# Transformer trunk: gated convolution, feed-forward, latent attention, feed-forward, final norm

A Trainium2 kernel in raw Bass, and a series of changes to it. Each change is traced through the code, then its result is given.

Each weight unit is loaded by DMA into a slot of `raw`; the scalar engine copies it into `wgt_hi`, the vector engine writes the remainder into `wgt_lo`, and the tensor engine forms each product from three matmuls over these halves. `make_plan` numbers the units and PSUM tiles in one global order, and the semaphores `w_hi`, `w_lo`, `w_used` and `tile_free` count along that order. In the attention phase the engines walk over eight pairs of heads: the tensor engine makes logits, transposes and weighted values, the scalar engine takes exponentials, the vector engine takes row maxima and normalises, and GPSIMD slices values and adds rope terms. All engine streams share one SBUF arena, and the tensor, scalar and vector engines share the eight PSUM banks of `ps`. The streams are ordered against each other by semaphore waits on absolute counts, most of which inside `Fori` loops are computed from the loop index.

## The inputs

The reference program's inputs, by name, type and shape:

~~~text
x: float32 [1, 512, 1024]
norm_mix_g: float32 [2, 1024]
norm_ffn_g: float32 [2, 1024]
ffn_w_gate: float32 [2, 1024, 2816]
ffn_w_up: float32 [2, 1024, 2816]
ffn_w_down: float32 [2, 2816, 1024]
final_norm_g: float32 [1024]
rel_bias: float32 [32, 16]
conv_w_in: float32 [1, 1024, 3072]
conv_w: float32 [1, 3, 1024]
conv_w_out: float32 [1, 1024, 1024]
mla_w_dq: float32 [1, 1024, 256]
mla_q_norm_g: float32 [1, 256]
mla_w_uq: float32 [1, 256, 1536]
mla_w_dkv: float32 [1, 1024, 288]
mla_kv_norm_g: float32 [1, 256]
mla_w_ukv: float32 [1, 256, 2048]
mla_w_o: float32 [1, 1024, 1024]
gmlp_w_in: float32 [0, 1024, 4096]
gmlp_ln_g: float32 [0, 2048]
gmlp_ln_b: float32 [0, 2048]
gmlp_w_s: float32 [0, 8, 128, 128]
gmlp_b_s: float32 [0, 8, 128]
gmlp_w_out: float32 [0, 2048, 1024]
swa_w_qkv: float32 [0, 1024, 1536]
swa_sinks: float32 [0, 16]
swa_w_o: float32 [0, 1024, 1024]
~~~

## The kernel

This version passes the check below. Parts that the changes do not touch are left out, as marked.

~~~python
from contextlib import ExitStack
import concourse.bass as bass
from concourse import mybir
F32 = mybir.dt.float32
F32R = mybir.dt.float32r
ACT = mybir.ActivationFunctionType
ALU = mybir.AluOpType
ds = bass.ds
P = 128
EPS = 1e-6
TILE_BANKS = 4
STAT_BANK = 7
def make_plan(n_hidden):
    shape = {
        "conv_in": (3, 8, [0, 1, 2], 3, [0, 1, 2]),
        "conv_out": (4, 2, [0, 1, 2, 3], 4, [0, 1, 2, 3]),
        "ffn0": (4, n_hidden // 2, [0, 1, 2, 3], 4, [0, 1, 2, 3]),
        "down0": (8, 4, [0, 1, 2, 3] * 2, 2, [0, 1]),
        "latent": (5, 1, [0, 1, 2, 3, 0], 5, [0, 1, 2, 3, 0]),
        "kv_up": (4, 1, [2, 3, 0, 1], 0, []),
        "q_up": (1, 8, [2], 0, []),
        "mla_out": (4, 2, [0, 1, 2, 3], 4, [0, 1, 2, 3]),
        "ffn1": (4, n_hidden // 2, [0, 1, 2, 3], 4, [0, 1, 2, 3]),
        "down1": (8, 4, [0, 1, 2, 3] * 2, 2, [0, 1]),
    }
    plan = {"shape": shape, "unit0": {}, "tile0": {"load": 0}, "home": []}
    slots, prev_unit, nth = [], [], []
    last, count = {}, {}
    banks = [t % TILE_BANKS for t in range(8)]
    for name, (ub, n, unit_slots, tb, tile_banks) in shape.items():
        plan["unit0"][name] = len(slots)
        plan["tile0"][name] = len(banks)
        for i in range(n):
            for u in range(ub):
# ... lines 35 to 53 left out
def trunk_kernel(nc, w, consts, out):
    x_dram = w["x"].rearrange("b s d -> (b s) d")
    out_dram = out.rearrange("b s d -> (b s) d")
    S, D = x_dram.shape
    F = w["ffn_w_gate"].shape[2]
    DC = D // P
    FC = F // P
    TB = S // P
    HEADS, NOPE, ROPE, VD = 16, 64, 32, 64
    QK = NOPE + ROPE
    HALF = ROPE // 2
    LORA = w["mla_w_dq"].shape[2]
    LC = LORA // P
    SCALE = float(QK) ** -0.5
    PAIRS = HEADS // 2
    PAIR_SRC = 2 * QK
# ... lines 70 to 73 left out
    DOWN = [(sum(quarter[:q]), quarter[q]) for q in range(4)]
# ... lines 75 to 80 left out
    G_ROWS = at
    L_OFF = [P * j * (j + 1) // 2 for j in range(TB)]
    L_COLS = L_OFF[-1] + TB * P
    PT_OFF = {0: 0, 1: 512, 3: 896, 2: 1024}
    with ExitStack() as ctx:
        cursor = [0]
        ARENA = 207 * 1024
        arena = ctx.enter_context(nc.sbuf_tensor("arena", [P, ARENA // 4], F32))
        base = nc.sbuf_base - ARENA
        def place(name, dims, dt, offset=None):
            size = 4
            for n in dims[1:]:
                size *= n
            size = -(-size // 32) * 32
            if offset is None:
                offset = cursor[0]
                cursor[0] += size
            assert offset + size <= ARENA
            return nc.alloc_sbuf_tensor_at(name, dims, dt, offset=base + offset), offset, offset + size
# ... lines 100 to 115 left out
        small, _, _ = place("small", [P, 64], F32)
        _, TMP, _ = place("tmp_region", [P, 5 * S + 2], F32)
        c_r, _, e = place("c_r", [P, S], F32, TMP)
        x_r, _, e = place("x_r", [P, S], F32, e)
        z, _, e = place("z", [P, S + 2], F32, e)
        cv, _, e = place("cv", [P, S], F32, e)
        y, _, e = place("y", [P, S], F32, e)
        gate_r, _, e = place("gate_r", [P, S], F32, TMP)
        up_r, _, e = place("up_r", [P, S], F32, e)
        act, _, e = place("act", [P, S], F32, e)
        h, _, e = place("h", [P, S], F32, e)
        q_T, _, e = place("q_T", [P, 2, S], F32, TMP)
        rope_s, _, e = place("rope_s", [P, S], F32, e)
        k_rope, _, e = place("k_rope", [P, S], F32, e)
        inv_lat, _, e = place("inv_lat", [P, S], F32, e)
        x_nat, _, _ = place("x_nat", [P, TB, D], F32, HID)
        gain_rows, _, _ = place("gain_rows", [P, P], F32, HL)
        LAT = DC
        FREE_HI, FREE_LO = HID + (LAT + 2 * LC) * S * 4, HL + (LAT + 2 * LC) * S * 4
        k_T, _, e = place("k_T", [QK, HEADS, S], F32, XG)
        assert e <= XG_END
        v_nat, _, e = place("v_nat", [P, TB, HEADS * VD], F32, FREE_HI)
        v_head, _, e = place("v_head", [P, 2, TB, VD], F32, e)
        mask, _, e = place("mask", [P, S], F32, e)
        assert e <= HL
        prob, _, e = place("prob", [P, 2, L_COLS], F32, FREE_LO)
        c_kv, _, e2 = place("c_kv", [P, LC, S], F32, e)
        c_q, _, e2 = place("c_q", [P, LC, S], F32, e2)
        rope, _, e2 = place("rope", [P, S], F32, e2)
        assert e2 <= HID_END
        prob_T, _, e = place("prob_T", [P, 1, L_COLS], F32, e)
# ... lines 147 to 154 left out
        ps = ctx.enter_context(nc.psum_tensor("ps", [P, 8, 512], F32))
        def sem(name):
            return ctx.enter_context(nc.semaphore(name))
# ... lines 158 to 183 left out
        def wait(eng, semaphore, value):
            if isinstance(value, int) and value <= 0:
                return
            eng.wait_ge(semaphore, value)
        def wait_apart(eng, semaphore, value):
            wait(eng, semaphore, value)
            if not isinstance(value, int):
                eng.sem_inc(passed[eng.engine], 1)
        def chunked(m):
            return m.rearrange("(c p) n -> p c n", p=P)
# ... lines 194 to 227 left out
        def load_unit(eng, name, i, u):
            v, s, prev, _ = unit_numbers(name, i, u)
            src, n, width = source(name, i, u)
            if prev is not None:
                wait_apart(eng, w_lo, prev + 1)
            dst = raw[:, s, 0:n * width].rearrange("p (c n) -> p c n", c=n)
            eng.dma_start(dst, src).then_inc(raw_in[s], 16)
        def split_parts(name, s, n, width, part):
# ... lines 236 to 246 left out
            return [(dst[:, 0:n * width], src)]
        def unit_hi(eng, name, i, u):
            v, s, prev, nth = unit_numbers(name, i, u)
            _, n, width = source(name, i, u)
            eng.wait_ge(raw_in[s], nth * 16)
            if prev is not None:
                wait(eng, w_used, prev + 1)
            for dst, src in split_parts(name, s, n, width, wgt_hi):
                ins = nc.scalar.activation(dst, src, ACT.Copy)
            ins.then_inc(w_hi, 1)
        def unit_lo(eng, name, i, u):
            v, s, prev, nth = unit_numbers(name, i, u)
            _, n, width = source(name, i, u)
            wait(eng, w_hi, v + 1)
            for (dst, src), (hi, _) in zip(split_parts(name, s, n, width, wgt_lo),
                                           split_parts(name, s, n, width, wgt_hi)):
                ins = nc.vector.tensor_tensor(dst, src, hi.bitcast(F32), ALU.subtract)
            ins.then_inc(w_lo, 1)
        def prepare(eng, make, name, i, u):
            ub, n, slots, _, _ = shape[name]
            if isinstance(i, int):
                for v in plan["after"].get(U0[name] + ub * i + u, []):
                    make(eng, *plan["home"][v])
                return
            ahead = u + len(set(slots))
            make(eng, name, i + ahead // ub, ahead % ub)
        def product(acc, wh, wl, xh, xl, first, last):
            nc.tensor.matmul(acc, wh, xh, start=first, stop=False)
            nc.tensor.matmul(acc, wh, xl, start=False, stop=False)
            return nc.tensor.matmul(acc, wl, xh, start=False, stop=last)
        def tile_wait(eng, name, i, t):
            _, _, _, tb, banks = shape[name]
            if isinstance(i, int):
                prev = plan["prev_tile"][T0[name] + tb * i + t]
                if prev is not None:
                    eng.wait_ge(tile_free, prev + 1)
            else:
                wait(eng, tile_free, i * tb + (plan["prev_tile"][T0[name] + tb + t] - tb + 1))
        def chunk_products(name, i, u, ks, ready, ready0):
            pe = nc.tensor
            v, s, _, _ = unit_numbers(name, i, u)
            if ks[0] == 0:
                tile_wait(pe, name, i, u)
                wait(pe, w_lo, v + 1)
            hi, lo = (xg_hi, xg_lo) if ready is x_lo else (hid_hi, hid_lo)
            acc = ps[:, shape[name][4][u], :]
            for k in ks:
                if isinstance(i, int) and i == 0 and u == 0:
                    pe.wait_ge(ready, ready0 + k + 1)
                col = slice(k * P, k * P + P)
                ins = product(acc, wgt_hi[:, s, col], wgt_lo[:, s, col], hi[:, k, :], lo[:, k, :],
                              k == 0, k == DC - 1)
            if ks[-1] == DC - 1:
                ins.then_inc(w_used, 1)
        early, late, every = list(range(DC - 1)), [DC - 1], list(range(DC))
        def first_two(name, ready, ready0, stat=None):
            chunk_products(name, 0, 0, early, ready, ready0)
            chunk_products(name, 0, 1, early[:2], ready, ready0)
            if stat is not None:
                statistic(sq_added, stat)
            chunk_products(name, 0, 1, early[2:], ready, ready0)
            chunk_products(name, 0, 0, late, ready, ready0)
            chunk_products(name, 0, 1, late, ready, ready0)
        stats = [0]
        def statistic(ready, count):
            pe = nc.tensor
            pe.wait_ge(ready, count)
            if stats[0]:
                pe.wait_ge(root_done, stats[0])
            stats[0] += 1
            nc.tensor.matmul(ps[:, STAT_BANK, :], ones[:, :], sq_sum[:, :], start=True, stop=True).then_inc(stat_done, 1)
        def make_root(eng, n, width):
            eng.wait_ge(stat_done, n + 1)
            if n:
                eng.wait_ge(inv_done, n)
            nc.scalar.activation(root[:, :], ps[:, STAT_BANK, :], ACT.Sqrt, scale=1.0 / width,
                                 bias=small[:, 48:49]).then_inc(root_done, 1)
        def make_inv(eng, n, to=inv):
            eng.wait_ge(root_done, n + 1)
            nc.vector.reciprocal(to[:, :], root[:, :]).then_inc(inv_done, 1)
            eng.wait_ge(inv_done, n + 1)
# ... lines 328 to 347 left out
        def latents(pool):
# ... lines 349 to 365 left out
            def v_slice(hd, par):
                wait(pool, pv_done, hd - 1)
                nc.gpsimd.tensor_copy(v_head[:, par, :, :], v_nat[:, :, ds(hd * VD, VD)]).then_inc(v_ready, 1)
            def add_rope(hd, par):
                wait(pool, q_step, 2 * hd + 2)
                nc.gpsimd.tensor_tensor(q_T[NOPE:QK, par, :], q_T[NOPE:QK, par, :], rope_s[NOPE:QK, :],
                                        ALU.add).then_inc(q_rope, 1)
            pool.wait_ge(k_rope_set, 1)
            for par in range(2):
                add_rope(par, par)
            pool.wait_ge(v_out, 2 * TB)
            def heads(i, ahead=True):
                for par in range(2):
                    hd = 2 * i + par
                    wait(pool, q_rope, hd + (2 if ahead else 0))
                    v_slice(hd, par)
                    if ahead:
                        wait(pool, v_ready, hd + 1)
                        add_rope(hd + 2, par)
            heads(0)
            with pool.Fori(1, PAIRS - 1) as i:
                heads(i)
            pool.wait_ge(q_rope, HEADS)
            heads(PAIRS - 1, ahead=False)
        @block.gpsimd
# ... lines 391 to 394 left out
            def clear_sum(n):
                if n:
                    pool.wait_ge(stat_done, stat_of[n])
                nc.gpsimd.memset(sq_sum[:, :], 0.0).then_inc(sq_zero, 1)
            def add_square(n, m, tile):
                wait(pool, tile_free, tile + 1)
                wait(pool, sq_added, m + n * DC)
                nc.gpsimd.tensor_tensor(sq[:, :], xT[:, ds(m, 1), :].rearrange("p a s -> p (a s)"),
                                        xT[:, ds(m, 1), :].rearrange("p a s -> p (a s)"), ALU.mult).then_inc(sq_new, 1)
                wait(pool, sq_new, m + (n * DC + 1))
                pool.wait_ge(sq_zero, n + 1)
                nc.gpsimd.tensor_tensor(sq_sum[:, :], sq_sum[:, :], sq[:, :], ALU.add).then_inc(sq_added, 1)
# ... lines 407 to 417 left out
        def _(sc):
            half = D // 4
            def load_gains(row, g):
                n = g.shape[0]
                sc.dma_start(gain_rows[row:row + n, :], g).then_inc(gain_in, 16)
            load_gains(rows["mix0"], w["norm_mix_g"].rearrange("l (r c) -> (l r) c", c=P))
            for c in range(1, 4, 2):
                sc.dma_start(x_nat[:, :, c * half:(c + 1) * half],
                             x_dram.rearrange("(t p) d -> p t d", p=P)[:, :, c * half:(c + 1) * half]).then_inc(x_in[c], 16)
            load_gains(rows["ffn0"], w["norm_ffn_g"].rearrange("l (r c) -> (l r) c", c=P))
            load_gains(rows["final"], w["final_norm_g"].rearrange("(r c) -> r c", c=P))
# ... lines 429 to 435 left out
            def chunk(t, m):
                return t[:, ds(m, 1), :].rearrange("p a s -> p (a s)")
            def gain_hi(m, tile, g):
                wait(sc, tile_free, tile + 1)
                nc.scalar.activation(chunk(xg_hi, m), chunk(xT, m), ACT.Copy,
                                     scale=gain[:, ds(m + rows[g], 1)]).then_inc(x_hi, 1)
# ... lines 442 to 445 left out
            def conv_body(i):
                prepare(sc, unit_hi, "conv_in", i, 0)
                prepare(sc, unit_hi, "conv_in", i, 1)
                wait(sc, y_new, i + 1)
                nc.scalar.activation(chunk(hid_hi, i), y[:, :], ACT.Copy).then_inc(y_hi, 1)
                prepare(sc, unit_hi, "conv_in", i, 2)
            with sc.Fori(0, DC - 1) as i:
                conv_body(i)
            conv_body(DC - 1)
            def out_body(name, i, g):
                for u in range(4):
                    gain_hi(4 * i + u, i * 4 + (T0[name] + u), g)
                    prepare(sc, unit_hi, name, i, u)
            out_body("conv_out", 0, "ffn0")
            out_body("conv_out", 1, "ffn0")
            def ffn(l, n_root):
                name = f"ffn{l}"
                make_root(sc, n_root, D)
                def body(i):
                    for t in range(2):
# ... lines 466 to 470 left out
                        wait(sc, h_new, n + 1)
                        nc.scalar.activation(chunk(hid_hi, 2 * i + t), h[:, :], ACT.Copy).then_inc(h_hi, 1)
                with sc.Fori(0, FC // 2 - 1) as i:
                    body(i)
                body(FC // 2 - 1)
            ffn(0, 1)
            def down0_body(i):
                for u in range(8):
                    if u % 4 == 3:
                        m = u // 4
                        gain_hi(2 * i + m, i * 2 + (T0["down0"] + m), "mix1")
                    prepare(sc, unit_hi, "down0", i, u)
            with sc.Fori(0, 3) as i:
                down0_body(i)
            down0_body(3)
            prepare(sc, unit_hi, "latent", 0, 0)
            prepare(sc, unit_hi, "latent", 0, 1)
            make_root(sc, 2, D)
            prepare(sc, unit_hi, "latent", 0, 2)
            def latent_hi(k, g):
                for c in range(LC):
                    n = LC * k + c
                    sc.wait_ge(lat_scaled, n + 1)
                    src = (c_kv, c_q)[k][:, c, :]
                    nc.scalar.activation(hid_hi[:, LAT + n, :], src, ACT.Copy,
                                         scale=gain[:, rows[g] + c:rows[g] + c + 1]).then_inc(lat_hi, 1)
            make_root(sc, 3, LORA)
            latent_hi(0, "kv_norm")
            prepare(sc, unit_hi, "latent", 0, 3)
            prepare(sc, unit_hi, "latent", 0, 4)
            def k_copy(n):
                sc.wait_ge(k_prod, n + 1)
                for par in range(2):
                    ins = nc.scalar.activation(k_T[0:NOPE, 2 * n + par, :], ps[64 * par:64 * par + NOPE, n % 4, :], ACT.Copy)
                ins.then_inc(k_out, 1)
            for n in range(4):
                k_copy(n)
            make_root(sc, 4, LORA)
            latent_hi(1, "q_norm")
            for u in range(4):
                prepare(sc, unit_hi, "kv_up", 0, u)
            for n in range(4, PAIRS):
                k_copy(n)
            def exponentials(hd, par):
                wait(sc, mx_neg, hd + 1)
                for j in range(TB):
                    blk = prob[:, par, L_OFF[j]:L_OFF[j] + (j + 1) * P]
                    ins = nc.scalar.activation(blk, blk, ACT.Exp, bias=neg_mx[:, par, j:j + 1], scale=SCALE,
                                               accum_out=sums[:, par, j:j + 1])
                ins.then_inc(exp_done, 1)
            def turned_copy(hd, par):
                wait(sc, p_turned, 3 * hd + 2)
                wait(sc, pv_done, hd - 1)
                nc.scalar.activation(prob_Ts[par][:, 0, 1024:1280], ps[:, 5, 0:256], ACT.Copy)
                wait(sc, p_turned, 3 * hd + 3)
                nc.scalar.activation(prob_Ts[par][:, 0, 512:1024], ps[:, 4, :], ACT.Copy).then_inc(pt_act, 1)
            def head_out(pair):
                wait(sc, pv_done, 2 * pair + 2)
                nc.scalar.activation(chunk(hid_hi, pair), ps[:, 6, :], ACT.Copy).then_inc(o_hi, 1)
            def q_copy(hd, par):
                wait(sc, q_prod, hd + 1)
                nc.scalar.activation(q_T[0:NOPE, par, :], ps[0:NOPE, 7, :], ACT.Copy).then_inc(q_nope, 1)
            q_copy(0, 0)
            q_copy(1, 1)
            prepare(sc, unit_hi, "q_up", 0, 0)
            def attend(i, first=False, ahead=True, prep=True):
                for par in range(2):
                    exponentials(2 * i + par, par)
                    if not (first and par == 0):
                        turned_copy(2 * i + (par - 1), 1 - par)
                    if ahead:
                        q_copy(2 * i + (2 + par), par)
                if not first:
                    head_out(i - 1)
                if prep:
                    unit_hi(sc, "q_up", i + 2, 0)
            attend(0, first=True)
            with sc.Fori(1, PAIRS - 2) as i:
                attend(i)
            attend(PAIRS - 2, prep=False)
            for v in range(U0["mla_out"], U0["mla_out"] + 4):
                unit_hi(sc, *plan["home"][v])
            attend(PAIRS - 1, ahead=False, prep=False)
            turned_copy(HEADS - 1, 1)
            head_out(PAIRS - 1)
            out_body("mla_out", 0, "ffn1")
            out_body("mla_out", 1, "ffn1")
            ffn(1, 5)
            def down1_body(i):
                for u in range(8):
                    if u % 4 == 3:
                        m = 2 * i + u // 4
                        wait(sc, tile_free, i * 2 + (T0["down1"] + u // 4 + 1))
                        wait(sc, out_turned, m - 1)
                        nc.scalar.activation(o_chunk[:, u // 4, :], chunk(xT, m), ACT.Copy,
                                             scale=gain[:, ds(m + rows["final"], 1)]).then_inc(out_scaled, 1)
                    prepare(sc, unit_hi, "down1", i, u)
# ... lines 568 to 571 left out
            sc.wait_ge(stat_done, 7)
            nc.scalar.activation(root_c, ps[:, STAT_BANK, 0:TB], ACT.Sqrt, scale=1.0 / D,
                                 bias=small[:, 48:49]).then_inc(root_done, 1)
            sc.wait_ge(inv_done, 7)
            sc.wait_ge(out_nat, DC)
            for t in range(1, TB, 2):
                nc.scalar.activation(o_nat[:, t, :], o_nat[:, t, :], ACT.Copy, scale=inv_c[:, t:t + 1]).then_inc(out_final[1], 1)
        @block.vector
        def _(ve):
            def chunk(t, m):
                return t[:, ds(m, 1), :].rearrange("p a s -> p (a s)")
            ve.wait_ge(gain_turned, 1)
            nc.vector.tensor_copy(gain[:, :], ps[:, 4, 0:G_ROWS]).then_inc(gain_ready, 1)
            ve.wait_ge(gain_ready, 1)
            unit_lo(ve, *plan["home"][0])
            unit_lo(ve, *plan["home"][1])
            def gain_lo(m, count, g):
                wait(ve, x_hi, count + 1)
                nc.vector.scalar_tensor_tensor(chunk(xg_lo, m), chunk(xT, m), gain[:, ds(m + rows[g], 1)],
                                               chunk(xg_hi, m).bitcast(F32), ALU.mult, ALU.subtract).then_inc(x_lo, 1)
            for m in range(DC + 1):
                if m < DC:
                    ve.wait_ge(x_turned, m + 1)
                    nc.vector.tensor_copy(xT[:, m, :], ps[:, m % TILE_BANKS, :]).then_inc(tile_free, 1)
                if m:
                    gain_lo(m - 1, m - 1, "mix0")
            unit_lo(ve, *plan["home"][2])
            make_inv(ve, 0)
            ve.wait_ge(z_pad, 1)
            def conv_body(i):
                unit = i * 3 + U0["conv_in"]
                step = 4 * i
                wait(ve, w_used, unit + 1)
                nc.vector.tensor_tensor(c_r[:, :], ps[:, 0, :], inv[:, :], ALU.mult).then_inc(tile_free, 1)
                prepare(ve, unit_lo, "conv_in", i, 0)
                wait(ve, w_used, unit + 2)
                nc.vector.tensor_tensor(x_r[:, :], ps[:, 1, :], inv[:, :], ALU.mult).then_inc(tile_free, 1)
                wait(ve, tile_free, i * 3 + (T0["conv_in"] + 2))
# ... lines 610 to 619 left out
                prepare(ve, unit_lo, "conv_in", i, 1)
                wait(ve, w_used, unit + 3)
                nc.vector.tensor_tensor(c_r[:, :], ps[:, 2, :], inv[:, :], ALU.mult).then_inc(tile_free, 1)
                wait(ve, tile_free, i * 3 + (T0["conv_in"] + 3))
# ... lines 624 to 632 left out
            def residual(m, bank, used):
                wait(ve, w_used, used)
                nc.vector.tensor_tensor(chunk(xT, m), ps[:, bank, :], chunk(xT, m), ALU.add).then_inc(tile_free, 1)
            def out_body(name, i, g, norm):
                for u in range(4):
                    m = 4 * i + u
                    residual(m, u, i * 4 + (U0[name] + u + 1))
                    wait(ve, tile_free, i * 4 + (T0[name] + u + 1))
                    gain_lo(m, m + norm * DC, g)
                    prepare(ve, unit_lo, name, i, u)
            out_body("conv_out", 0, "ffn0", 1)
            out_body("conv_out", 1, "ffn0", 1)
            def ffn(l, n_inv):
                name = f"ffn{l}"
                make_inv(ve, n_inv)
                def body(i):
                    for t in range(2):
                        n = 2 * i + (t + l * FC)
                        used, tile = i * 4 + (U0[name] + 2 * t), i * 4 + (T0[name] + 2 * t)
                        wait(ve, w_used, used + 1)
                        nc.vector.tensor_tensor(gate_r[:, :], ps[:, 2 * t, :], inv[:, :], ALU.mult).then_inc(tile_free, 1)
                        prepare(ve, unit_lo, name, i, 2 * t)
                        wait(ve, w_used, used + 2)
                        nc.vector.tensor_tensor(up_r[:, :], ps[:, 2 * t + 1, :], inv[:, :], ALU.mult).then_inc(tile_free, 1)
                        wait(ve, tile_free, tile + 2)
# ... lines 658 to 661 left out
                        nc.vector.tensor_tensor(chunk(hid_lo, 2 * i + t), h[:, :],
                                                chunk(hid_hi, 2 * i + t).bitcast(F32), ALU.subtract).then_inc(h_lo, 1)
                with ve.Fori(0, FC // 2 - 1) as i:
                    body(i)
                body(FC // 2 - 1)
            ffn(0, 1)
            def down0_body(i):
                for u in range(8):
                    if u % 4 == 3:
                        t = u // 4
                        m = 2 * i + t
                        residual(m, t, i * 8 + (U0["down0"] + u + 1))
                        wait(ve, tile_free, i * 2 + (T0["down0"] + t + 1))
                        gain_lo(m, m + 2 * DC, "mix1")
                    prepare(ve, unit_lo, "down0", i, u)
# ... lines 677 to 681 left out
            for c in range(LC):
                ve.wait_ge(w_used, L0 + c + 1)
                nc.vector.tensor_tensor(c_kv[:, c, :], ps[:, c, :], inv[:, :], ALU.mult).then_inc(tile_free, 1)
                prepare(ve, unit_lo, "latent", 0, c)
            ve.wait_ge(w_used, L0 + LC + 1)
            ve.wait_ge(tables_in, 32)
            nc.vector.tensor_tensor(k_rope[NOPE:QK, :], ps[NOPE:QK, 2, :], rope[NOPE:QK, :], ALU.mult).then_inc(rope_step, 1)
            nc.vector.tensor_tensor(rope_s[NOPE:QK, :], ps[QK:P, 2, :], rope[QK:P, :], ALU.mult).then_inc(tile_free, 1)
            ve.wait_ge(rope_step, 1)
            ve.wait_ge(tile_free, B0 + LC + 1)
            nc.vector.tensor_tensor(k_rope[NOPE:QK, :], k_rope[NOPE:QK, :], rope_s[NOPE:QK, :], ALU.add).then_inc(rope_step, 1)
            ve.wait_ge(rope_step, 2)
            nc.vector.tensor_tensor(k_rope[NOPE:QK, :], k_rope[NOPE:QK, :], inv[NOPE:QK, :], ALU.mult).then_inc(k_rope_done, 1)
            prepare(ve, unit_lo, "latent", 0, LC)
            def c_q_out(c):
                ve.wait_ge(w_used, L0 + LC + 2 + c)
                nc.vector.tensor_tensor(c_q[:, c, :], ps[:, (3, 0)[c], :], inv[:, :], ALU.mult).then_inc(tile_free, 1)
            def latent_lo(k, n_inv, g):
# ... lines 700 to 705 left out
                for c in range(LC):
                    n = LC * k + c
                    ve.wait_ge(lat_hi, n + 1)
                    nc.vector.scalar_tensor_tensor(hid_lo[:, LAT + n, :], c_[:, c, :],
                                                   gain[:, rows[g] + c:rows[g] + c + 1],
                                                   hid_hi[:, LAT + n, :].bitcast(F32), ALU.mult,
                                                   ALU.subtract).then_inc(lat_lo, 1)
            latent_lo(0, 3, "kv_norm")
            prepare(ve, unit_lo, "latent", 0, LC + 1)
            c_q_out(1)
            prepare(ve, unit_lo, "latent", 0, LC + 2)
            def v_copy(n):
                ve.wait_ge(v_prod, n + 1)
                nc.vector.tensor_copy(v_nat[:, n % TB, (n // TB) * 512:(n // TB + 1) * 512],
                                      ps[:, 4 + n % 3, :]).then_inc(v_out, 1)
# ... lines 721 to 725 left out
            def rope_q(hd, par):
                wait(ve, q_prod, hd + 1)
                wait(ve, q_rope, hd)
                nc.vector.tensor_tensor(rope_s[NOPE:QK, :], ps[QK:P, 7, :], rope[QK:P, :], ALU.mult).then_inc(q_step, 1)
                nc.vector.tensor_tensor(q_T[NOPE:QK, par, :], ps[NOPE:QK, 7, :], rope[NOPE:QK, :], ALU.mult).then_inc(q_step, 1)
# ... lines 731 to 736 left out
            def row_max(hd, par):
                wait(ve, p_turned, 3 * (hd - 2) + 3)
                for n, j in enumerate((3, 1, 2, 0)):
                    W = (j + 1) * P
# ... lines 741 to 746 left out
                    if n != 2:
                        ins.then_inc(s_read, 1)
                wait(ve, s_read, 3 * hd + 3)
                nc.vector.tensor_scalar(neg_mx[:, par, :], mx[:, par, :], -SCALE, None, ALU.mult).then_inc(mx_neg, 1)
            def turned_copy(hd, par):
                wait(ve, p_turned, 3 * hd + 1)
                wait(ve, pv_done, hd - 1)
                nc.vector.tensor_copy(prob_Ts[par][:, 0, 0:512], ps[:, 3, :]).then_inc(pt_dve, 1)
            def normalise(hd, par):
                wait(ve, exp_done, hd + 1)
                wait(ve, p_ready, hd - 1)
                nc.vector.reciprocal(rec[:, par, :], sums[:, par, :]).then_inc(rec_done, 1)
                wait(ve, rec_done, hd + 1)
                for j in range(TB):
                    blk = prob[:, par, L_OFF[j]:L_OFF[j] + (j + 1) * P]
                    ins = nc.vector.tensor_scalar(blk, blk, rec[:, par, j:j + 1], None, ALU.mult)
                ins.then_inc(p_ready, 1)
            def head_out(pair):
                wait(ve, o_hi, pair + 1)
                nc.vector.tensor_tensor(chunk(hid_lo, pair), ps[:, 6, :], chunk(hid_hi, pair).bitcast(F32),
                                        ALU.subtract).then_inc(o_lo, 1)
            def attend(i, first=False, ahead=True, prep=True):
                for par in range(2):
                    row_max(2 * i + par, par)
                    if not (first and par == 0):
                        turned_copy(2 * i + (par - 1), 1 - par)
                    normalise(2 * i + par, par)
                    if ahead:
                        rope_q(2 * i + (2 + par), par)
                if not first:
                    head_out(i - 1)
                if prep:
                    unit_lo(ve, "q_up", i + 2, 0)
            attend(0, first=True)
            with ve.Fori(1, PAIRS - 2) as i:
                attend(i)
            attend(PAIRS - 2, prep=False)
            for v in range(U0["mla_out"], U0["mla_out"] + 4):
                unit_lo(ve, *plan["home"][v])
            attend(PAIRS - 1, ahead=False, prep=False)
            turned_copy(HEADS - 1, 1)
            head_out(PAIRS - 1)
            out_body("mla_out", 0, "ffn1", 3)
            out_body("mla_out", 1, "ffn1", 3)
            ffn(1, 5)
            def copy_out(m, bank):
                wait(ve, out_turned, m + 1)
                nc.vector.tensor_copy(o_nat[:, :, ds(m * P, P)],
                                      ps[:, bank, :].rearrange("p (t f) -> p t f", t=TB)).then_inc(out_nat, 1)
            def down1_body(i, first=False):
                for u in range(8):
# ... lines 798 to 808 left out
            copy_out(DC - 1, 5)
            ve.wait_ge(root_done, 7)
            nc.vector.reciprocal(inv_c, root_c).then_inc(inv_done, 1)
            ve.wait_ge(inv_done, 7)
            ve.wait_ge(out_nat, DC)
            for t in range(0, TB, 2):
                nc.vector.tensor_scalar(o_nat[:, t, :], o_nat[:, t, :], inv_c[:, t:t + 1], None, ALU.mult).then_inc(out_final[0], 1)
        @block.tensor
        def _(pe):
            pe.wait_ge(ident_in, 16)
            for m in range(DC):
# ... lines 820 to 830 left out
                ins.then_inc(x_turned, 1)
            def wide_phase(name, ready, ready0, stat=None):
                first_two(name, ready, ready0, stat)
                for u in range(2, shape[name][0]):
                    chunk_products(name, 0, u, every, ready, ready0)
                later_bodies(name, ready, ready0)
            def later_bodies(name, ready, ready0):
                with pe.Fori(1, shape[name][1]) as i:
                    for u in range(shape[name][0]):
                        chunk_products(name, i, u, every, ready, ready0)
            def down_tile(name, i, t, turn=None):
                l = int(name[-1])
                for q in range(4):
                    u = 4 * t + q
                    v, s, _, _ = unit_numbers(name, i, u)
                    if q == 0:
                        tile_wait(pe, name, i, t)
                    wait(pe, w_lo, v + 1)
                    c0, n = DOWN[q]
                    for k in range(n):
# ... lines 851 to 855 left out
                        ins = product(ps[:, t, :], wgt_hi[:, s, col], wgt_lo[:, s, col], hid_hi[:, c, :],
                                      hid_lo[:, c, :], c == 0, c == FC - 1)
                    ins.then_inc(w_used, 1)
                    if q == 1 and turn is not None:
                        turn()
# ... lines 861 to 879 left out
            chunk_products("latent", 0, 4, every, x_lo, 2 * DC)
            def lat(part, n):
                return part[:, LAT + n, :]
            q_slot = shape["q_up"][2][0]
            def q_product(hd, par, pair):
                wait(pe, q_nope, hd)
                wait(pe, q_rope, hd)
                if par == 0:
                    wait(pe, w_lo, pair + (U0["q_up"] + 1))
                for c in range(LC):
                    col = slice((2 * c + par) * P, (2 * c + par + 1) * P)
                    ins = product(ps[:, 7, :], wgt_hi[:, q_slot, col], wgt_lo[:, q_slot, col], lat(hid_hi, LC + c),
                                  lat(hid_lo, LC + c), c == 0, c == LC - 1)
                return ins
            def q_pair(pair, par):
                hd = 2 * pair + par
                ins = q_product(hd, par, pair)
                ins.then_inc(q_prod, 1)
            def q_used(pair):
                wait(pe, q_prod, 2 * pair + 2)
                pe.sem_inc(w_used, 1)
            n_k, n_v = 0, 0
            for half in range(2):
                units = [U0["kv_up"] + 2 * half + n for n in range(2)]
                slot = plan["slots"][units[0]]
                pe.wait_ge(w_lo, units[1] + 1)
                for pair in range(4):
                    if n_k < 4:
                        pe.wait_ge(tile_free, plan["tile0"]["mla_out"])
                    else:
                        pe.wait_ge(k_out, n_k - 3)
                    s = slot + pair // 2
                    for c in range(LC):
                        if n_k == 0:
                            pe.wait_ge(lat_lo, c + 1)
                        col = (2 * c + pair % 2) * P
                        wh, wl = (part[:, s, col:col + P] for part in (wgt_hi, wgt_lo))
                        ins = product(ps[:, n_k % 4, :], wh, wl, lat(hid_hi, c), lat(hid_lo, c), c == 0, c == LC - 1)
                    ins.then_inc(k_prod, 1)
                    n_k += 1
                if half == 0:
                    statistic(lat_sum, 2)
                else:
                    pe.wait_ge(lat_lo, 2 * LC)
                    pe.wait_ge(root_done, 5)
                    q_pair(0, 0)
                for b in range(TB):
                    if n_v >= 3:
                        pe.wait_ge(v_out, n_v - 2)
                    tok = slice(b * P, (b + 1) * P)
                    for c in range(LC):
                        vh, vl = (part[:, slot:slot + 2, 512 + c * 256:768 + c * 256] for part in (wgt_hi, wgt_lo))
                        acc = ps[:, 4 + n_v % 3, :].rearrange("p (s n) -> p s n", s=2)
                        nc.tensor.matmul(acc, lat(hid_hi, c)[:, tok], vh, start=c == 0, stop=False)
                        nc.tensor.matmul(acc, lat(hid_hi, c)[:, tok], vl, start=False, stop=False)
                        ins = nc.tensor.matmul(acc, lat(hid_lo, c)[:, tok], vh, start=False, stop=c == LC - 1)
                    ins.then_inc(v_prod, 1)
                    n_v += 1
                    if half == 1 and b == 1:
                        q_pair(0, 1)
                pe.wait_ge(v_prod, n_v)
                pe.wait_ge(k_prod, n_k)
                pe.sem_inc(w_used, 2)
            q_used(0)
            pe.wait_ge(k_out, PAIRS)
            pe.wait_ge(k_rope_set, 1)
            def logits(hd, par):
                wait(pe, q_nope, hd + 1)
                wait(pe, q_rope, hd + 1)
                for n, js in enumerate(((3,), (1,), (2, 0))):
                    wait(pe, s_read, 3 * (hd - 1) + (n + 1))
                    for j in js:
                        W = (j + 1) * P
                        bank, col = {3: (0, 0), 1: (2, 0), 2: (1, 0), 0: (1, 384)}[j]
                        ins = nc.tensor.matmul(ps[:, bank, col:col + W], q_T[0:QK, par, j * P:(j + 1) * P],
                                               k_T[0:QK, ds(hd, 1), 0:W].rearrange("p a w -> p (a w)"),
                                               start=True, stop=True)
                    ins.then_inc(s_prod, 1)
            def turn(hd, par):
                wait(pe, p_ready, hd + 1)
                for n, bs in enumerate(((0,), (2,), (1, 3))):
                    if n == 0:
                        wait(pe, pt_dve, hd)
                    if n == 1:
                        wait(pe, pt_act, hd)
                    for b in bs:
                        bank, col = {0: (3, 0), 2: (5, 0), 1: (4, 0), 3: (4, 384)}[b]
                        for j in range(b, TB):
                            ins = nc.tensor.transpose(ps[:, bank, col + (j - b) * P:col + (j - b + 1) * P],
                                                      prob[:, par, L_OFF[j] + b * P:L_OFF[j] + (b + 1) * P], ident)
                    ins.then_inc(p_turned, 1)
            def weigh(hd, par, pair):
                wait(pe, pt_dve, hd + 1)
                wait(pe, pt_act, hd + 1)
                wait(pe, v_ready, hd + 1)
                if par == 0:
                    wait(pe, o_lo, pair)
                for b in range(TB):
                    n = (TB - b) * P
                    ins = nc.tensor.matmul(ps[VD * par:VD * par + VD, 6, b * P:S], v_head[:, par, b, :],
                                           prob_Ts[par][:, 0, PT_OFF[b]:PT_OFF[b] + n], start=b == 0, stop=b == TB - 1)
                ins.then_inc(pv_done, 1)
            def attend(i, first=False, ahead=True):
                for par in range(2):
                    logits(2 * i + par, par)
                    if not (first and par == 0):
                        turn(2 * i + (par - 1), 1 - par)
                    if not first:
                        weigh(2 * i + (par - 2), par, i - 1)
                    if ahead:
                        q_pair(i + 1, par)
                if ahead:
                    q_used(i + 1)
            attend(0, first=True)
            with pe.Fori(1, PAIRS - 1) as i:
                attend(i)
            attend(PAIRS - 1, ahead=False)
            pe.wait_ge(s_read, 3 * HEADS)
            chunk_products("mla_out", 0, 0, every[:6], o_lo, 0)
            turn(HEADS - 1, 1)
            weigh(HEADS - 2, 0, PAIRS - 1)
            chunk_products("mla_out", 0, 1, every[:6], o_lo, 0)
            weigh(HEADS - 1, 1, PAIRS - 1)
            chunk_products("mla_out", 0, 0, [6], o_lo, 0)
            chunk_products("mla_out", 0, 1, [6], o_lo, 0)
            chunk_products("mla_out", 0, 2, early, o_lo, 0)
            for u in range(3):
                chunk_products("mla_out", 0, u, late, o_lo, 0)
            pe.wait_ge(pt_dve, HEADS)
            chunk_products("mla_out", 0, 3, every, o_lo, 0)
            later_bodies("mla_out", o_lo, 0)
            wide_phase("ffn1", x_lo, 3 * DC, stat=4 * DC)
            def turn_out(m, buf):
                wait(pe, out_scaled, m + 1)
                wait(pe, out_nat, m - 1)
                for t in range(TB):
                    ins = nc.tensor.transpose(ps[:, 4 + buf, t * P:(t + 1) * P], o_chunk[:, buf, t * P:(t + 1) * P], ident)
                ins.then_inc(out_turned, 1)
            down_tile("down1", 0, 0)
            down_tile("down1", 0, 1, turn=lambda: turn_out(0, 0))
            with pe.Fori(1, 4) as i:
                down_tile("down1", i, 0, turn=lambda: turn_out(2 * i - 1, 1))
                down_tile("down1", i, 1, turn=lambda: turn_out(2 * i, 0))
            turn_out(DC - 1, 1)
            pe.wait_ge(sq_added, 5 * DC)
            pe.wait_ge(root_done, 6)
            for t in range(TB):
                ins = nc.tensor.matmul(ps[:, STAT_BANK, t:t + 1], sq_sum[:, t * P:(t + 1) * P], ones[:, 0:1],
                                       start=True, stop=True)
            ins.then_inc(stat_done, 1)
_INS = ["x", "norm_mix_g", "norm_ffn_g", "ffn_w_gate", "ffn_w_up", "ffn_w_down", "final_norm_g", "conv_w_in",
# ... lines 1031 to 1044 left out
def kernel(**inputs):
# ... lines 1046 to 1050 left out
    for name in _INS:
        a = np.ascontiguousarray(inputs[name])
        arrays[f"in_{name}"] = a
        args[name] = nc.dram_tensor(f"in_{name}", a.shape, mybir.dt.from_np(a.dtype), kind="ExternalInput").ap()
# ... lines 1055 to 1057 left out
    consts = nc.dram_tensor("constants", table.shape, F32, kind="ExternalInput").ap()
    out = nc.dram_tensor("out", shape, F32, kind="ExternalOutput").ap()
# ... lines 1060 to 1063 left out
~~~

## The check

Each version is built for the chip and then run in the instruction-level simulator with its race detector on. The run must end, and the outputs must be finite and agree with the reference within bounds. A version can fail by a data race (a PSUM bank conflict among them), a semaphore race, a deadlock, NaN or inf, wrong values, a read of memory that it has not written, or a refusal by the build. The simulator fills memory that was never written with NaN and refuses most reads of bytes that still belong to an earlier tile.

## Change 1, to the kernel above

This one passes the check and is taken as given; a later change starts from it.

~~~diff
--- before.py
+++ after.py
@@ -545,7 +545,8 @@
                 if prep:
                     unit_hi(sc, "q_up", i + 2, 0)
             attend(0, first=True)
-            with sc.Fori(1, PAIRS - 2) as i:
+            attend(1)
+            with sc.Fori(2, PAIRS - 2) as i:
                 attend(i)
             attend(PAIRS - 2, prep=False)
             for v in range(U0["mla_out"], U0["mla_out"] + 4):
@@ -991,7 +992,8 @@
                 if ahead:
                     q_used(i + 1)
             attend(0, first=True)
-            with pe.Fori(1, PAIRS - 1) as i:
+            attend(1)
+            with pe.Fori(2, PAIRS - 1) as i:
                 attend(i)
             attend(PAIRS - 1, ahead=False)
             pe.wait_ge(s_read, 3 * HEADS)
@@ -1011,7 +1013,7 @@
             wide_phase("ffn1", x_lo, 3 * DC, stat=4 * DC)
             def turn_out(m, buf):
                 wait(pe, out_scaled, m + 1)
-                wait(pe, out_nat, m - 1)
+                wait(pe, out_nat, m)
                 for t in range(TB):
                     ins = nc.tensor.transpose(ps[:, 4 + buf, t * P:(t + 1) * P], o_chunk[:, buf, t * P:(t + 1) * P], ident)
                 ins.then_inc(out_turned, 1)
~~~

## Change 2, to the kernel above

~~~diff
--- before.py
+++ after.py
@@ -929,17 +929,36 @@
                     tok = slice(b * P, (b + 1) * P)
                     for c in range(LC):
                         vh, vl = (part[:, slot:slot + 2, 512 + c * 256:768 + c * 256] for part in (wgt_hi, wgt_lo))
-                        acc = ps[:, 4 + n_v % 3, :].rearrange("p (s n) -> p s n", s=2)
+                        acc = ps[:, 4 + n_v % 2, :].rearrange("p (s n) -> p s n", s=2)
                         nc.tensor.matmul(acc, lat(hid_hi, c)[:, tok], vh, start=c == 0, stop=False)
                         nc.tensor.matmul(acc, lat(hid_hi, c)[:, tok], vl, start=False, stop=False)
                         ins = nc.tensor.matmul(acc, lat(hid_lo, c)[:, tok], vh, start=False, stop=c == LC - 1)
                     ins.then_inc(v_prod, 1)
                     n_v += 1
-                    if half == 1 and b == 1:
-                        q_pair(0, 1)
                 pe.wait_ge(v_prod, n_v)
                 pe.wait_ge(k_prod, n_k)
                 pe.sem_inc(w_used, 2)
+            def q_product(hd, par, pair):
+                wait(pe, q_nope, hd)
+                wait(pe, q_rope, hd)
+                if par == 0:
+                    wait(pe, w_lo, pair + (U0["q_up"] + 1))
+                for c in range(LC):
+                    col = slice((2 * c + par) * P, (2 * c + par + 1) * P)
+                    ins = product(ps[:, 7, :], wgt_hi[:, 0, col], wgt_lo[:, 0, col], lat(hid_hi, LC + c),
+                                  lat(hid_lo, LC + c), c == 0, c == LC - 1)
+                return ins
+            def q_pair(pair, par):
+                hd = 2 * pair + par
+                ins = q_product(hd, par, pair)
+                ins.then_inc(q_prod, 1)
+            def q_used(pair):
+                wait(pe, q_prod, 2 * pair + 2)
+                pe.sem_inc(w_used, 1)
+            pe.wait_ge(lat_lo, 2 * LC)
+            pe.wait_ge(root_done, 5)
+            q_pair(0, 0)
+            q_pair(0, 1)
             q_used(0)
             pe.wait_ge(k_out, PAIRS)
             pe.wait_ge(k_rope_set, 1)
@@ -994,20 +1013,12 @@
             with pe.Fori(1, PAIRS - 1) as i:
                 attend(i)
             attend(PAIRS - 1, ahead=False)
-            pe.wait_ge(s_read, 3 * HEADS)
-            chunk_products("mla_out", 0, 0, every[:6], o_lo, 0)
             turn(HEADS - 1, 1)
             weigh(HEADS - 2, 0, PAIRS - 1)
-            chunk_products("mla_out", 0, 1, every[:6], o_lo, 0)
             weigh(HEADS - 1, 1, PAIRS - 1)
-            chunk_products("mla_out", 0, 0, [6], o_lo, 0)
-            chunk_products("mla_out", 0, 1, [6], o_lo, 0)
-            chunk_products("mla_out", 0, 2, early, o_lo, 0)
-            for u in range(3):
-                chunk_products("mla_out", 0, u, late, o_lo, 0)
+            pe.wait_ge(s_read, 3 * HEADS)
             pe.wait_ge(pt_dve, HEADS)
-            chunk_products("mla_out", 0, 3, every, o_lo, 0)
-            later_bodies("mla_out", o_lo, 0)
+            wide_phase("mla_out", o_lo, 0)
             wide_phase("ffn1", x_lo, 3 * DC, stat=4 * DC)
             def turn_out(m, buf):
                 wait(pe, out_scaled, m + 1)
~~~

The change accumulates the value products in two banks, issues both first query products after the `kv_up` loop with weights from slot 0, and runs `mla_out` through `wide_phase` after the last `weigh`. Two things are to be checked: whether `v_copy` reads the bank that each value product writes, and whether slot 0 of `wgt_hi` and `wgt_lo` holds the `q_up` unit when `q_product` reads it.

`v_copy(n)` reads `ps[:, 4 + n % 3, :]`: copies 0, 1 and 2 read banks 4, 5 and 6. The tensor engine now writes `ps[:, 4 + n_v % 2, :]`, so products 0, 1 and 2 go to banks 4, 5 and 4. The guard `if n_v >= 3:` with `pe.wait_ge(v_out, n_v - 2)` fits three banks; product 2 waits for no copy. `v_copy(0)` waits for `v_prod` 1, which orders it after product 0 only. Product 2 can thus write bank 4 on all partitions while `v_copy(0)` reads it. The Trainium skill, "PSUM — Partial Sum Buffer", says such a pair raises an error and returns wrong data. Copy 2 would also read bank 6, which no value product writes.

`q_slot` is 2, from `"q_up": (1, 8, [2], 0, [])`. Slot 0 belongs to the third `kv_up` unit, so `wgt_hi[:, 0, col]` is the wrong weight. The call `q_pair(0, 0)` inside the loop also remains, so head 0 is produced twice. Both faults come in or after half 1; product 2 belongs to half 0, so the bank race is met first.

Verdict: it fails with a data race.

Result: the version failed with a data race.

~~~text
PsumBankConflict: PSUM bank conflict (core 0): DVE READ(ps) and the earlier PE WRITE(ps) both use PSUM bank 4, partitions 0-31, and nothing orders them: the earlier instruction is PE instruction #2552 and engine DVE is only synchronized with PE instructions through #2540. Two engines may not access one 2048-byte PSUM bank within the same 32-partition quadrant at the same time, reads included and whether or not their bytes overlap (here partitions 0-127 on PE and 0-127 on DVE): the bank is one single-ported RAM per partition and the hardware does not arbitrate. On trn2 the NEFF runs to completion and NRT reports TRAINIUM_NC_ERROR_TYPE_PSUM_COLLISION (NRT_EXEC_COMPLETED_WITH_ERR, code 1004), a colliding read can return corrupted data and a colliding Activation or DVE write is mostly dropped; measured for every pairing of a PE write, an Activation read or write and a DVE read or write in one block, clean across quadrants and across banks. Order the two with a semaphore wait, or put them on different banks. (neuron-cc's scheduler fences such pairs, in a pass concourse does not run; Tile serializes the accesses to each PSUM bank.)
[cut]
~~~

## Change 3, on top of change 1

~~~diff
--- before.py
+++ after.py
@@ -779,7 +779,8 @@
                 if prep:
                     unit_lo(ve, "q_up", i + 2, 0)
             attend(0, first=True)
-            with ve.Fori(1, PAIRS - 2) as i:
+            attend(1)
+            with ve.Fori(2, PAIRS - 2) as i:
                 attend(i)
             attend(PAIRS - 2, prep=False)
             for v in range(U0["mla_out"], U0["mla_out"] + 4):
~~~

The change takes `attend(1)` out of the vector engine's `Fori` loop, which now starts at 2. Two things are to be checked: whether `unit_lo(ve, "q_up", 3, 0)` with a Python integer gets the same unit number and slot as the loop would give, and whether `row_max`, `turned_copy`, `normalise` and `head_out` still run once per head or pair with unchanged semaphore counts.

`"q_up": (1, 8, [2], 0, [])` gives one unit per body and the single slot 2, so body 3 is unit U0["q_up"] + 3 in slot 2, whether 3 is a Python integer or i + 2 at i = 1. The tensor engine uses the same numbering in `wait(pe, w_lo, pair + (U0["q_up"] + 1))`. `attend(0, first=True)` already passes an integer here, for body 2. The calls now cover 2, then 3, then 4 to 7 from the loop over 2 to 5, each once.

PAIRS is 8, so the passes are 0, 1, 2 to 5, 6 and 7. The peeled pass runs `row_max` and `normalise` for heads 2 and 3, `turned_copy` for heads 1 and 2, and `head_out(0)`. `row_max` raises `s_read` three times per head, on n = 0, 1 and 3, matching `3 * hd + 3`. The waits depend on the head or the pair alone: `p_turned` 3 for head 2, `p_ready` 1, `o_hi` 1. Of the printed waits, only `pv_done` for head 1 differs: its value 0 is skipped as an integer, where a register wait for 0 passes at once. Every awaited count stays the same.

Verdict: it passes the check.

Result: the version passed the check.

## Change 4, on top of change 3

~~~diff
--- before.py
+++ after.py
@@ -545,8 +545,7 @@
                 if prep:
                     unit_hi(sc, "q_up", i + 2, 0)
             attend(0, first=True)
-            attend(1)
-            with sc.Fori(2, PAIRS - 2) as i:
+            with sc.Fori(1, PAIRS - 2) as i:
                 attend(i)
             attend(PAIRS - 2, prep=False)
             for v in range(U0["mla_out"], U0["mla_out"] + 4):
@@ -1014,7 +1013,7 @@
             wide_phase("ffn1", x_lo, 3 * DC, stat=4 * DC)
             def turn_out(m, buf):
                 wait(pe, out_scaled, m + 1)
-                wait(pe, out_nat, m)
+                wait(pe, out_nat, m - 1)
                 for t in range(TB):
                     ins = nc.tensor.transpose(ps[:, 4 + buf, t * P:(t + 1) * P], o_chunk[:, buf, t * P:(t + 1) * P], ident)
                 ins.then_inc(out_turned, 1)
~~~

The change puts the scalar engine's `attend(1)` back into its `Fori` loop and lowers the `out_nat` wait in `turn_out` from `m` to `m - 1`. Two things are to be checked: whether `out_nat` at `m - 1` shows that the bank `4 + buf` has been copied out before `turn_out(m)` overwrites it, and whether the scalar loop's semaphore counts match the peeled tensor and vector streams.

`turn_out(m, buf)` is called as (0, 0), then (2i - 1, 1) and (2i, 0) for i = 1 to 3, then (7, 1). For m from 2 on, bank `4 + buf` was therefore last written by `turn_out(m - 2)`; for m = 1, bank 5 was last read by the scalar engine's `turned_copy(HEADS - 1, 1)`, which `weigh(HEADS - 1, 1, PAIRS - 1)` awaited through `pt_act`. `copy_out(k)` waits for `out_turned` k + 1, so before `turn_out(m)` only copies 0 to m - 1 can run. The version it starts from asked for `out_nat` m at that point, which can be reached only if the vector stream issues exactly copies 0 to m - 1 first, for each m from 1 to 7. The copies are thus in chunk order, and `out_nat` at m - 1 means that copies 0 to m - 2 are finished. Copy m - 1 may still run, but it reads the other bank.

The scalar loop now covers i = 1 to 5, followed by `attend(6)` and `attend(7)`, so heads 0 to 15 occur once each. At i = 1 it waits for `mx_neg` 3 and 4, `p_turned` 5 and 6 for head 1, `q_prod` 5 and 6, and `pv_done` 2 in `head_out(0)`. The peeled vector and tensor passes raise these same head-numbered counts, and `exp_done`, `pt_act` and `q_nope` still rise once per head.

Verdict: it passes the check.

Result: the version passed the check.

## Change 5, to the kernel above

~~~diff
--- before.py
+++ after.py
@@ -496,21 +496,22 @@
                                          scale=gain[:, rows[g] + c:rows[g] + c + 1]).then_inc(lat_hi, 1)
             make_root(sc, 3, LORA)
             latent_hi(0, "kv_norm")
-            prepare(sc, unit_hi, "latent", 0, 3)
             prepare(sc, unit_hi, "latent", 0, 4)
             def k_copy(n):
                 sc.wait_ge(k_prod, n + 1)
                 for par in range(2):
                     ins = nc.scalar.activation(k_T[0:NOPE, 2 * n + par, :], ps[64 * par:64 * par + NOPE, n % 4, :], ACT.Copy)
                 ins.then_inc(k_out, 1)
-            for n in range(4):
-                k_copy(n)
+            k_copy(0)
+            k_copy(1)
             make_root(sc, 4, LORA)
             latent_hi(1, "q_norm")
+            k_copy(2)
+            k_copy(3)
+            for n in range(4, PAIRS):
+                k_copy(n)
             for u in range(4):
                 prepare(sc, unit_hi, "kv_up", 0, u)
-            for n in range(4, PAIRS):
-                k_copy(n)
             def exponentials(hd, par):
                 wait(sc, mx_neg, hd + 1)
                 for j in range(TB):
@@ -548,8 +549,7 @@
             with sc.Fori(1, PAIRS - 2) as i:
                 attend(i)
             attend(PAIRS - 2, prep=False)
-            for v in range(U0["mla_out"], U0["mla_out"] + 4):
-                unit_hi(sc, *plan["home"][v])
+            prepare(sc, unit_hi, "q_up", PAIRS - 1, 0)
             attend(PAIRS - 1, ahead=False, prep=False)
             turned_copy(HEADS - 1, 1)
             head_out(PAIRS - 1)
@@ -584,7 +584,6 @@
             nc.vector.tensor_copy(gain[:, :], ps[:, 4, 0:G_ROWS]).then_inc(gain_ready, 1)
             ve.wait_ge(gain_ready, 1)
             unit_lo(ve, *plan["home"][0])
-            unit_lo(ve, *plan["home"][1])
             def gain_lo(m, count, g):
                 wait(ve, x_hi, count + 1)
                 nc.vector.scalar_tensor_tensor(chunk(xg_lo, m), chunk(xT, m), gain[:, ds(m + rows[g], 1)],
~~~

The change removes or replaces several `unit_hi` calls, removes one early `unit_lo` call, and reorders `k_copy` against `make_root`, `latent_hi` and the `kv_up` preparations. Two things are to be checked: whether every weight unit is still split once in plan order, so that `w_hi` and `w_lo` reach each awaited count, and whether `k_copy(n)` for `n >= 4` needs no unit that the scalar engine prepares after it.

`unit_lo` raises `w_lo` once per call, and `chunk_products` uses that count as a unit number: `wait(pe, w_lo, v + 1)`. The plan starts with `conv_in` in slots 0, 1 and 2, so `plan["home"][1]` is unit 1 in slot 1. The vector engine now splits unit 0, making `w_lo` 1, and next unit 2 into slot 2, making it 2. Unit 1's products wait for `w_lo` 2, receive it from unit 2's split, and read `wgt_lo[:, 1, col]`. Nothing has written that slot. The vector call `prepare(ve, unit_lo, "conv_in", i, 1)` stands behind `wait(ve, w_used, unit + 2)`, which needs unit 1's products to finish; the call for position 0 looks three units ahead, to slot 0.

`k_copy(4)` waits for `k_prod` 5, and half 1 on the tensor engine waits for `w_lo` at U0["kv_up"] + 4. The scalar side also loses its direct splits of the four `mla_out` units, while the vector engine still calls `unit_lo` for each. All of that lies behind `conv_in`, so the read of unwritten `wgt_lo` is met first.

Verdict: it reads memory that it has not written, or goes out of bounds.

Result: the version read memory that it had not written, or went out of bounds.

~~~text
RuntimeError: Attempt to read data for sbuf tensor wgt_lo_55 (id: 13) accessed memory that's uninitialized
~~~
